# A change to a kernel

A Trainium2 kernel in raw Bass. Each change is traced through the code before it is run; then its result is given, and at the end why.

## The inputs

From the reference program:

~~~python
D_MODEL = 2048
BATCH = 1
SEQ = 256
DEPTH = 1
CHUNK = 64
N_MIXERS = 3
HEAD_DIM = 64
ROPE_THETA = 10000.0
MAX_START_FRAME = 4096
RMS_EPS = 1e-6
SUBLN_EPS = 1e-5
MASK_VALUE = -1e30
SWA_WINDOW = 128
SWA_WINDOW_CHUNKS = SWA_WINDOW // CHUNK
SWA_Q_HEADS = D_MODEL // HEAD_DIM
SWA_KV_HEADS = 8
SWA_GROUP = SWA_Q_HEADS // SWA_KV_HEADS
DIFF_HEADS = D_MODEL // (2 * HEAD_DIM)
DIFF_Q_BLOCK = 128
RWKV_HEAD = 64
RWKV_HEADS = D_MODEL // RWKV_HEAD
RWKV_DECAY_LORA = 96
RWKV_AAA_LORA = 96
RWKV_GATE_LORA = 256
RWKV_LNX_EPS = 64e-5
FFN_HIDDEN = ((8 * D_MODEL // 3 + 255) // 256) * 256
N_SWA_LAYERS = (DEPTH + N_MIXERS - 1) // N_MIXERS
N_DIFF_LAYERS = (DEPTH + N_MIXERS - 2) // N_MIXERS
N_RWKV_LAYERS = DEPTH // N_MIXERS
kernel_name = "hybrid_swa_diff_rwkv7_adaln_sandwich"
~~~

The reference program's inputs, by name, type and shape:

~~~text
x: float32 [1, 256, 2048]
c: float32 [1, 2048]
positions: int32 [1, 256]
mod_w: float32 [1, 2048, 12288]
mod_b: float32 [1, 12288]
norm_g: float32 [1, 4, 2048]
ffn_w_in: float32 [1, 2048, 11264]
ffn_w_out: float32 [1, 5632, 2048]
swa_w_qkv: float32 [1, 2048, 3072]
swa_w_o: float32 [1, 2048, 2048]
swa_sinks: float32 [1, 32]
diff_w_qkv: float32 [0, 2048, 6144]
diff_w_o: float32 [0, 2048, 2048]
diff_lambda: float32 [0, 4, 64]
diff_subln_g: float32 [0, 128]
rwkv_mu: float32 [0, 6, 2048]
rwkv_w_rkv: float32 [0, 3, 2048, 2048]
rwkv_w_o: float32 [0, 2048, 2048]
rwkv_w0: float32 [0, 2048]
rwkv_w1: float32 [0, 2048, 96]
rwkv_w2: float32 [0, 96, 2048]
rwkv_a0: float32 [0, 2048]
rwkv_a1: float32 [0, 2048, 96]
rwkv_a2: float32 [0, 96, 2048]
rwkv_g1: float32 [0, 2048, 256]
rwkv_g2: float32 [0, 256, 2048]
rwkv_k_k: float32 [0, 2048]
rwkv_k_a: float32 [0, 2048]
rwkv_r_k: float32 [0, 32, 64]
rwkv_lnx_g: float32 [0, 2048]
rwkv_lnx_b: float32 [0, 2048]
~~~

## The kernel

This version passes the check below. Parts that the changes do not touch are left out, as marked.

~~~python
from contextlib import ExitStack
import concourse.bass as bass
from concourse import mybir
P = 128
F32 = mybir.dt.float32
F32R = mybir.dt.float32r
I32 = mybir.dt.int32
ACT = mybir.ActivationFunctionType
ALU = mybir.AluOpType
AX = mybir.AxisListType
D = 2048
T = 256
HB = T // P
KT = D // P
N = 512
# ... lines 16 to 18 left out
CHUNK = 64
# ... lines 20 to 25 left out
SCALE = float(HD) ** -0.5
RMS_EPS = 1e-6
WP = 4
WRING = 4
SRING = 2
MHALF = D // 2
MPN = 8
# ... lines 33 to 36 left out
G_F2 = G_F1 + 2 * WP * FB
# ... lines 38 to 41 left out
def after(q, s, n=1):
    return q + (s + n) // 4, (s + n) % 4
def build(nc, x, crow, cT, mod_h, pos, invf, mod_w, modbT, gT, w_qkv, w_o, sinks, w_in, w_out, out):
    with ExitStack() as ctx:
        def sb(name, shape, dt=F32):
            return ctx.enter_context(nc.sbuf_tensor(name, shape, dt))
        def sem(name):
            return ctx.enter_context(nc.semaphore(name))
# ... lines 50 to 56 stand in the diff
        ident = sb("ident", [P, P])
        ones = sb("ones", [P, P])
        gcol = sb("gcol", [P, 4, KT])
        mbias = sb("mbias", [P, 6 * KT])
        modT = sb("modT", [P, 6 * KT])
        acol = sb("acol", [P, KT])
        vcol = sb("vcol", [P, KT])
# ... lines 64 to 69 left out
        rstd = sb("rstd", [P, 8])
# ... lines 71 to 75 left out
        base = (nc.sbuf_base + 31) // 32 * 32
# ... lines 77 to 88 left out
        oThi = at("oThi", 0, [P, KT, T], F32R)
        oTlo = at("oTlo", 16, [P, KT, T], F32R)
# ... lines 91 to 101 left out
        whi_in = at("whi_in", 0, [P, 2, WP, N], F32R)
        wlo_in = at("wlo_in", 16, [P, 2, WP, N], F32R)
        y = at("y", 32, [P, HB, D])
        x1 = at("x1", 48, [P, HB, D])
# ... lines 106 to 108 left out
        hf = at("hf", 76, [P, 2, 4 * P])
# ... lines 110 to 114 left out
        ps = ctx.enter_context(nc.psum_tensor("ps", [P, 8, N], F32))
# ... lines 116 to 118 left out
        w_loaded = [sem(f"w_loaded{s}") for s in range(WRING)]
        hi_done, lo_half, lo_done = sem("hi_done"), sem("lo_half"), sem("lo_done")
        pe_done = sem("pe_done")
        m_loaded = [sem(f"m_loaded{s}") for s in range(MRING)]
        g_loaded = [sem(f"g_loaded{s}") for s in range(GRING)]
        gate_loaded = [sem(f"gate_loaded{s}") for s in range(2)]
        acc_step = sem("acc_step")
        cz_zero, g_step, g_evac, reduced, mod_added = (
            sem(n) for n in ("cz_zero", "g_step", "g_evac", "reduced", "mod_added"))
        cb_in, g_in, gain_in, cb_pe = sem("cb_in"), sem("g_in"), sem("gain_in"), sem("cb_pe")
        c_in, k_in, x_in, x1_in = sem("c_in"), sem("k_in"), sem("x_in"), sem("x1_in")
        consts = sem("consts")
        id_zero, id_done = sem("id_zero"), sem("id_done")
        silu_c = sem("silu_c")
        setup = sem("setup")
        sines = sem("sines")
        tables = sem("tables")
        xsq, xms, xrs, xn, xt, nT_done = (sem(n) for n in ("xsq", "xms", "xrs", "xn", "xt", "nT_done"))
        a1, hf_done, hhi_done, h_ready = (sem(n) for n in ("a1", "hf_done", "hhi_done", "h_ready"))
        half_done, half_evac = sem("half_done"), sem("half_evac")
        rope_a, rope_b, rope_c = sem("rope_a"), sem("rope_b"), sem("rope_c")
        zeros, v_shift = sem("zeros"), sem("v_shift")
        qk_pe, qT_done, kT_done = sem("qk_pe"), sem("qT_done"), sem("kT_done")
        sc_pe, rmax, m_ready, es_sum, es_done = (
            sem(n) for n in ("sc_pe", "rmax", "m_ready", "es_sum", "es_done"))
        p_exp, den_sum, r_ready, p_act = (
            sem(n) for n in ("p_exp", "den_sum", "r_ready", "p_act"))
        pt_pe, pt_act = sem("pt_pe"), sem("pt_act")
        pv_pe, oThi_done, oT_ready = sem("pv_pe"), sem("oThi_done"), sem("oT_ready")
# ... lines 148 to 154 stand in the diff
        gk_hi, gk_lo = sem("gk_hi"), sem("gk_lo")
        y2_bank, y2sq, y2sum, y2ms, y2rs, y2_step, y2_pool, y2_gated, y2_scaled, stored = (
            sem(n) for n in ("y2_bank", "y2sq", "y2sum", "y2ms", "y2rs", "y2_step", "y2_pool", "y2_gated", "y2_scaled", "stored"))
        def vector_of(k):
            return MOD_ORDER[k // MPN]
        def done_of(n):
            return MPN * (MOD_ORDER.index(n) if isinstance(n, int) and n < GT_F else n - 8)
        def split_of(q, s):
            g = 4 * q + s if isinstance(q, int) else 0
# ... lines 164 to 171 stand in the diff
        block = ctx.enter_context(nc.Block())
        @block.sync
        def _(sp):
            def load_w(q, s, src, first=False):
                if not first:
                    for done in (hi_done, lo_done):
                        sp.wait_ge(done, 4 * q + s - 3)
                sp.dma_start(raw[:, s], src).then_inc(w_loaded[s], 16)
            def load_g(n, j):
                p = GP * n + j
                if p >= GRING:
                    sp.wait_ge(g_step, p - GRING + 1)
                sp.dma_start(graw[p % GRING], mod_h[n, j]).then_inc(g_loaded[p % GRING], 16)
            def load_m(n, j):
                if not (isinstance(n, int) and n == 4 and j < 4):
                    sp.wait_ge(acc_step, done_of(n) + j - 3)
                f, half = piece_of(j)
                src = mod_w[bass.ds(4 * (n - 4 if isinstance(n, int) and n < 8 else n - 8) + f, 1), :,
                            half * MHALF:(half + 1) * MHALF]
                sp.dma_start(mraw[:, j % 4], src.rearrange("a p k -> p (a k)")).then_inc(m_loaded[j % 4], 16)
            def block_src(w, r, col):
                return w[bass.ds(col, 1), r].rearrange("a p t n -> p (a t) n")
            sp.dma_start(ccol[:, :], cT).then_inc(c_in, 16)
            sp.dma_start(cb[0:1, :], crow).then_inc(cb_in, 16)
            def load_first_w(g):
                load_w(g // 4, g % 4, block_src(w_qkv, g // 3, (NB, NB + 1, 0)[g % 3]), first=g < 4)
            def load_block(g):
                if g < 24:
                    src = block_src(w_qkv, g % 4, g // 4 - 2)
                elif g < 40:
                    n, k = WO_ORDER[g - 24]
                    src = block_src(w_o, k, n)
                elif g < 56:
                    c, r = F_FIRST[g - 40]
                    src = block_src(w_in, r, (0, FB, 1, FB + 1)[c])
                else:
                    src = block_src(w_in, g - 56, 2)
                load_w(g // 4, g % 4, src)
            def load_mods(m, count):
                for k in range(m, m + count):
                    load_m(vector_of(k), k % MPN)
# ... lines 213 to 278 left out
            load_mods(76, 1)
            load_block(37)
            load_mods(77, 2)
            sp.wait_ge(oT_ready, 8)
# ... lines 283 to 319 stand in the diff
                        col = FB + i if u == 0 else i + 1
                        load_w(11 + 2 * i + u, s, block_src(w_in, s, col))
                        if with_mod:
                            for j in F_MOD[4 * u + s]:
                                load_m(GT_F - 2 + i, j)
            with sp.Fori(2, 6) as i:
                f1_ahead(i, True)
            with sp.Fori(6, FB - 1) as i:
# ... lines 328 to 330 left out
            with sp.Fori(0, FT // 4) as i:
                for s in range(4):
                    src = w_out.rearrange("(k s p) (a n) -> s p k a n", p=P, s=4, n=N)[s][:, bass.ds(i, 1)]
                    load_w(G_F2 // 4 + i, s, src)
            for b, e, done, count in ((0, 0, y2_step, 1), (0, 1, y2_step, 2), (0, 2, y2_step, 3), (0, 3, y2_step, 4),
                                      (1, 0, y2_step, 5), (1, 1, y2_step, 6), (1, 3, y2_pool, 1), (1, 2, y2_step, 7)):
                sp.wait_ge(done, count)
                cs = slice(e * N, (e + 1) * N)
                sp.dma_start(out[b * P:(b + 1) * P, cs], x1[:, b, cs]).then_inc(stored, 16)
            sp.wait_ge(stored, 16 * NB * HB)
        @block.scalar
        def _(act):
            A = nc.scalar.activation
            def hi(q, s):
                act.wait_ge(w_loaded[s], 16 * (q + 1))
                g = 4 * q + s
                if not isinstance(g, int):
# ... lines 348 to 353 stand in the diff
                act.dma_start(x0[:, b], x[b * P:(b + 1) * P, :]).then_inc(x_in, 16)
            act.dma_start(gcol[:], gT).then_inc(gain_in, 16)
            for dst, src in ((posi, pos), (freq, invf), (sinkp, sinks)):
                act.dma_start(dst[:], src).then_inc(k_in, 16)
            act.wait_ge(c_in, 16)
            act.wait_ge(cz_zero, 1)
            A(ccz[:, :, 0], ccol[:, :], ACT.Silu).then_inc(silu_c, 1)
            for e in range(NB):
                act.wait_ge(cb_pe, e + 1)
                A(cb[:, e * N:(e + 1) * N], ps[:, e], ACT.Silu).then_inc(silu_c, 1)
            act.wait_ge(x_in, 32)
            for b in range(HB):
                A(nT[:, 8 * b:8 * b + 8].rearrange("p k t -> p (k t)"), x0[:, b], ACT.Square,
                  accum_out=ssq[:, b, 0:1]).then_inc(xsq, 1)
            for b in range(HB):
                act.wait_ge(xrs, b + 1)
                A(x0[:, b], x0[:, b], ACT.Copy, scale=rstd[:, b:b + 1]).then_inc(xn, 1)
            def sums_out(n):
# ... lines 372 to 375 left out
                A(sums[:, n % 2], ps[:, 6 + n % 2], ACT.Copy).then_inc(g_evac, 1)
            for b in range(HB):
                for r in range(4):
                    act.wait_ge(xt, 4 * b + r + 1)
                    A(nT[:, 4 * r:4 * r + 4, b * P:(b + 1) * P],
                      ps[:, X_BANKS[4 * b + r]].rearrange("p (k t) -> p k t", t=P), ACT.Copy).then_inc(nT_done, 1)
            def half_ready(sig, count, q, b):
                if b == 0:
                    act.wait_ge(sig, count)
                else:
                    act.wait_ge(pe_done, 4 * q + 4)
            sums_out(0)
            for c in range(4):
                act.wait_ge(hf_done, c + 1)
                A(hThi[:, 4 * c:4 * c + 4], nT[:, 4 * c:4 * c + 4], ACT.Copy).then_inc(hhi_done, 1)
# ... lines 391 to 394 left out
                if c == 0:
                    act.wait_ge(setup, SETUP_ANGLES)
                    A(ropeC[:, :, 0:HALF], ropeC[:, :, 0:HALF], ACT.Sin).then_inc(sines, 1)
                    A(ropeS[:, :, HALF:], ropeS[:, :, HALF:], ACT.Sin).then_inc(sines, 1)
            for e, dst in enumerate((qs, vr, qs)):
                for b in range(HB):
                    act.wait_ge(half_done if b == 0 else pe_done, e + 1 if b == 0 else 10 + e)
                    if e == 2 and b == 0:
                        act.wait_ge(rope_c, 1)
                    A(dst[:, b], ps[:, 2 * e + b], ACT.Copy).then_inc(half_evac, 1)
# ... lines 405 to 411 left out
            def probs(i, x):
                act.wait_ge(m_ready, 2 * i + x + 1)
                for u in range(2):
                    for t in range(4):
                        k = keys_of(x, t)
                        p = A(pS[:, x, u, t, 0:k], ps[:, 2 + 2 * x + u, t * P:t * P + k], ACT.Exp,
                              bias=negm[:, x, u, t:t + 1], scale=SCALE, accum_out=den[:, x, u, t:t + 1])
                p.then_inc(p_exp, 1)
                act.wait_ge(es_sum, 2 * i + x + 1)
                A(esink[:, x], esink[:, x], ACT.Exp).then_inc(es_done, 1)
# ... lines 422 to 428 left out
            def pT_out(i):
                for x in range(2):
                    for u in range(2):
                        act.wait_ge(pt_pe, 4 * i + 2 * x + u + 1)
                        A(pT[:, x, u], ps[:, 2 + 2 * x + u], ACT.Copy).then_inc(pt_act, 1)
            def kT_out():
                for e in range(2):
                    act.wait_ge(qk_pe, e + 1)
                    A(kT[:, 2 * e:2 * e + 2].rearrange("p a t -> p (a t)"), ps[:, 4 + e],
                      ACT.Copy).then_inc(kT_done, 1)
# ... lines 439 to 450 left out
            def evac_q(i, b):
# ... lines 452 to 454 left out
                A(qs[:, b], ps[:, b], ACT.Copy).then_inc(half_evac, 1)
# ... lines 456 to 482 left out
            def copy_y(w, bank):
                for b in range(HB):
                    if b == 0:
                        act.wait_ge(half_done, 7 + w)
                    else:
                        act.wait_ge(pe_done, (32, 33, 36)[w])
                    A(y[:, b, w * N:(w + 1) * N], ps[:, bank + b], ACT.Copy).then_inc(half_evac, 1)
# ... lines 490 to 513 left out
            def grow_evac(rnd, b0, n0):
                for e in range(2):
                    act.wait_ge(diag_pe, n0 + 2 * rnd + e + 1)
                    A(grow[:, bass.ds((2 * rnd + e) * N, N)], ps[:, b0 + e],
                      ACT.Copy).then_inc(grow_done, 1)
# ... lines 519 to 534 left out
            def squares_y3(b):
                half_ready(half_done, 10, 9, b)
                A(y[:, b, 3 * N:], ps[:, b], ACT.Square, accum_out=ssq[:, b, 3:4]).then_inc(ysq, 1)
            def squares_x1(b):
                for e in range(4):
# ... lines 540 to 582 stand in the diff
            act.wait_ge(f3_done, 1)
            A(hThi[:, 12:16], nq3[:, :, :], ACT.Copy).then_inc(h3_hi, 1)
            hi(13, 0)
            hi(13, 1)
            for b in range(HB):
                act.wait_ge(f_half if b == 0 else pe_done, 53 if b else 1)
                A(sg[:, b], ps[:, b], ACT.Silu).then_inc(silu_done, 1)
            hi(13, 2)
            hi(13, 3)
            act.wait_ge(gu_done, 2)
            for b in range(HB):
                act.wait_ge(f_half if b == 0 else pe_done, 55 if b else 3)
                A(sg[:, b], ps[:, 4 + b], ACT.Silu).then_inc(silu_done, 1)
            act.wait_ge(gu_pe, 1)
            A(guT[:, 0:4, 0:P], ps[:, 2].rearrange("p (k t) -> p k t", t=P), ACT.Copy).then_inc(guT_done, 1)
            hi(14, 0)
            def f1(i, tail):
                q = 10 + 2 * i
                for u in range(2):
                    for s in range(4):
# ... lines 603 to 605 left out
                        if u == 0 and s == 1:
                            act.wait_ge(gu_pe, 2 * i - 1)
                            A(guT[:, bass.ds(4 * i - 4, 4), 0:P],
                              ps[:, 6].rearrange("p (k t) -> p k t", t=P), ACT.Copy).then_inc(guT_done, 1)
                        if u == 0 and s == 3:
                            act.wait_ge(gu_done, 2 * i)
                            for b in range(HB):
                                half_ready(f_half, 2 * i + 1, q, b)
                                A(sg[:, b], ps[:, b], ACT.Silu).then_inc(silu_done, 1)
                        if tail and u == 1 and s in (0, 2):
                            grow_evac(s // 2, 4, 4)
            def gk(i, s):
                act.wait_ge(pe_done, G_F2 + 4 * i + s - 3)
                if isinstance(i, int) and i == 0 and s == 0:
                    act.wait_ge(guT_done, 2 * (FB - 1))
                A(hThi[:, s], guT[:, bass.ds(4 * i + s, 1)].rearrange("p k t -> p (k t)"),
                  ACT.Copy).then_inc(gk_hi, 1)
# ... lines 623 to 626 left out
            A(guT[:, 4 * FB - 4:4 * FB, 0:P], ps[:, 6].rearrange("p (k t) -> p k t", t=P),
              ACT.Copy).then_inc(guT_done, 1)
            q2 = G_F2 // 4
            def f2(i, end=False):
                for s in range(4):
                    if s < 3:
                        gk(i, s + 1)
                        hi(*after(q2 + i, s))
                    elif not end:
                        gk(i + 1, 0)
                        hi(*after(q2 + i, s))
# ... lines 638 to 642 left out
            for n in range(HB * NB):
                act.wait_ge(y2_bank, n + 1)
                A(guT[:, 2 * n:2 * n + 2].rearrange("p k t -> p (k t)"), ps[:, n], ACT.Square,
                  accum_out=ssq[:, n // NB, n % NB:n % NB + 1]).then_inc(y2sq, 1)
            act.wait_ge(y2rs, 2)
            act.wait_ge(y2_gated, 8)
            A(gated(1, 3), gated(1, 3), ACT.Copy, scale=rstd[:, 5:6]).then_inc(y2_scaled, 1)
# ... lines 650 to 659 stand in the diff
                f, half = piece_of(j)
                done = done_of(n)
                dst = modT[:, bass.ds(4 * n + f, 1)]
                dve.wait_ge(m_loaded[j % 4], 16 * (done // 4 + j // 4 + 1))
                if half:
                    dve.wait_ge(acc_step, done + j - 1)
                V.tensor_tensor_reduce(mraw[:, j % 4], mraw[:, j % 4], cb[:, half * MHALF:(half + 1) * MHALF],
                                       1.0, dst if half else mbias[:, bass.ds(4 * n + f, 1)],
                                       ALU.mult, ALU.add, dst).then_inc(acc_step, 1)
            count = [0]
            def link(ins):
                count[0] += 1
                ins.then_inc(setup, 1)
                dve.wait_ge(setup, count[0])
# ... lines 674 to 676 left out
            def lo_of(g):
                lo(g // 4, g % 4)
            def mods(m, count):
                for k in range(m, m + count):
                    mod(vector_of(k), k % MPN)
# ... lines 682 to 685 left out
            V.tensor_scalar(stat[:, 12:14], ssq[:, :, 0], 1.0 / D, RMS_EPS, ALU.mult, ALU.add).then_inc(xms, 1)
            def modulate(c):
                ks = slice(4 * c, 4 * c + 4)
                dve.wait_ge(reduced, c + 1)
                V.tensor_tensor(modT[:, ks], ps[:, 6 + c % 2, 0:4], mbias[:, ks], ALU.add).then_inc(mod_added, 1)
                dve.wait_ge(acc_step, MPN * (c + 1))
# ... lines 692 to 695 left out
                for k in range(4 * c, 4 * c + 4):
                    ins = V.tensor_scalar(nT[:, k], nT[:, k], acol[:, k:k + 1], modT[:, k:k + 1],
                                          ALU.mult, ALU.add)
                ins.then_inc(hf_done, 1)
            def h_lo(c):
                dve.wait_ge(hhi_done, c + 1)
                V.tensor_tensor(hTlo[:, 4 * c:4 * c + 4], nT[:, 4 * c:4 * c + 4],
                                hThi[:, 4 * c:4 * c + 4].bitcast(F32), ALU.subtract).then_inc(h_ready, 1)
# ... lines 704 to 796 left out
            def gate_mod(c):
                bank = (6, 7, 6, 0)[c]
# ... lines 799 to 877 left out
            V.tensor_tensor(vcol[:, :], modT[:, 2 * KT:3 * KT], gcol[:, 1], ALU.mult).then_inc(vc, 1)
# ... lines 879 to 881 left out
            lo_of(34)
            mods(75, 2)
            lo_of(35)
            mods(77, 1)
            lo_of(36)
            mods(78, 1)
            def gate(cols, count):
                dve.wait_ge(grow_done, count)
# ... lines 890 to 892 left out
            def z_last(b):
                dve.wait_ge(ysq, 7 + b)
                V.tensor_tensor(y[:, b, 3 * N:], ps[:, b], grow[:, 3 * N:], ALU.mult).then_inc(z_done, 1)
            def norm_y(b):
                dve.wait_ge(ysq, 7 + b)
                V.tensor_scalar(stat[:, 6 + b:7 + b], ssq[:, b, 3:4], 1.0 / D, stat[:, 4 + b:5 + b], ALU.mult,
                                ALU.add).then_inc(yms, 1)
            def residual(b):
                dve.wait_ge(z_done, 3 + b)
                dve.wait_ge(yrs, 2 * b + 1)
                for e in range(4):
# ... lines 904 to 910 stand in the diff
                V.tensor_scalar(stat[:, 8 + b:9 + b], stat[:, b:b + 1], 1.0 / D, RMS_EPS, ALU.mult,
# ... lines 912 to 918 stand in the diff
            def h2_mod(n):
# ... lines 920 to 926 stand in the diff
                                          ps[:, H2_BANKS[n], t * P:(t + 1) * P],
                                          acol[:, k:k + 1], modT[:, 3 * KT + k:3 * KT + k + 1],
                                          ALU.mult, ALU.add)
                ins.then_inc(hf2, 1)
            def h2_lo(n):
                b, r = n // 4, n % 4
                dve.wait_ge(hhi2, n + 1 - n // 4)
                V.tensor_tensor(hTlo[:, 4 * r:4 * r + 4, b * P:(b + 1) * P],
                                hf[:, n % 2].rearrange("p (k t) -> p k t", t=P),
                                hThi[:, 4 * r:4 * r + 4, b * P:(b + 1) * P].bitcast(F32),
                                ALU.subtract).then_inc(h2_ready, 1)
            lo_of(37)
            mods(79, 1)
            dve.wait_ge(half_evac, 16)
            dve.wait_ge(ysq, 4)
            gate(slice(0, 2 * N), 4)
            lo(9, 2)
            dve.wait_ge(ysq, 6)
            gate(slice(2 * N, 3 * N), 4)
            V.tensor_reduce(stat[:, 12:14], ssq[:, :, 0:3], AX.X, ALU.add).then_inc(ychain, 1)
            dve.wait_ge(ychain, 1)
            V.tensor_scalar(stat[:, 4:6], stat[:, 12:14], 1.0 / D, RMS_EPS, ALU.mult, ALU.add).then_inc(ychain, 1)
            dve.wait_ge(ychain, 2)
            lo(9, 3)
            dve.wait_ge(acc_step, MPN * 10)
            V.scalar_tensor_tensor(acol[:, 0:12], modT[:, 4 * KT:4 * KT + 12], 1.0, gcol[:, 2, 0:12], ALU.add,
# ... lines 953 to 975 stand in the diff
                V.scalar_tensor_tensor(acol[:, 12:16], modT[:, 4 * KT + 12:5 * KT], 1.0, gcol[:, 2, 12:16], ALU.add,
                                       ALU.mult).then_inc(a2, 1)
                dve.wait_ge(nq_done, 2)
                dve.wait_ge(a2, 2)
                for t in range(4):
                    k = 12 + t
                    ins = V.tensor_scalar(nq3[:, t], nq3[:, t], acol[:, k:k + 1], modT[:, 3 * KT + k:3 * KT + k + 1],
                                          ALU.mult, ALU.add)
                ins.then_inc(f3_done, 1)
            def gu_of(i, bank, half, done):
                for b in range(HB):
# ... lines 987 to 1000 stand in the diff
            lo_of(55)
            dve.wait_ge(gu_pe, 2)
            V.tensor_copy(guT[:, 0:4, P:2 * P], ps[:, 3].rearrange("p (k t) -> p k t", t=P)).then_inc(guT_done, 1)
            lo_of(56)
            gu_of(1, 6, 4, 56)
            def f1(i, with_mod, tail):
                q = 10 + 2 * i
                for u in range(2):
                    for s in range(4):
                        if tail and u == 1 and s == 3:
                            gk_low(0, 0)
                        lo(*after(q + u, s))
# ... lines 1013 to 1019 left out
                for b in range(HB):
                    if b == 0:
                        dve.wait_ge(f_half, 2 * i + 2)
                    else:
                        dve.wait_ge(pe_done, 4 * (q + 1) + 4)
                    dve.wait_ge(silu_done, 2 * i + b + 1)
                    V.tensor_tensor(gu[:, b], sg[:, b], ps[:, 2 + b], ALU.mult).then_inc(gu_done, 1)
            def gk_low(i, s):
                dve.wait_ge(gk_hi, 4 * i + s + 1)
                V.tensor_tensor(hTlo[:, s], guT[:, bass.ds(4 * i + s, 1)].rearrange("p k t -> p (k t)"),
                                hThi[:, s].bitcast(F32), ALU.subtract).then_inc(gk_lo, 1)
            for i in range(2, 6):
                f1(i, True, False)
            dve.wait_ge(acc_step, MPN * 16)
            dve.wait_ge(diag_done, 2)
            V.tensor_tensor(vcol[:, :], modT[:, 5 * KT:6 * KT], gcol[:, 3], ALU.mult).then_inc(vc, 1)
# ... lines 1036 to 1065 left out
            def out_y2(b, e):
                cs = slice(e * N, (e + 1) * N)
                dve.wait_ge(y2rs, b + 1)
                dve.wait_ge(y2_gated, GATED_ORDER.index((b, e)) + 1)
# ... lines 1070 to 1082 left out
        def _(pool):
            G = nc.gpsimd
            def inv_root(dst, src, done):
                G.tensor_tensor(dst, src, mhalf[:, :], ALU.pow).then_inc(done, 1)
            G.memset(ident[:, :], 0.0).then_inc(id_zero, 1)
# ... lines 1088 to 1120 left out
            pool.wait_ge(vc, 1)
            diagonals(diag1, 0)
            pool.wait_ge(diag_pe, 2)
            diagonals(diag1, 1)
            def rstds(n):
# ... lines 1126 to 1144 stand in the diff
            pool.wait_ge(diag_pe, 6)
            diagonals(diag3, 1)
            pool.wait_ge(y2ms, 1)
            inv_root(rstd[:, 4:5], stat[:, 10:11], y2rs)
            pool.wait_ge(y2ms, 2)
            inv_root(rstd[:, 5:6], stat[:, 11:12], y2rs)
            pool.wait_ge(y2_scaled, 1)
            G.tensor_tensor(x1[:, 1, 3 * N:], x1[:, 1, 3 * N:], gated(1, 3), ALU.add).then_inc(y2_pool, 1)
        @block.tensor
        def _(pe):
            mm = nc.tensor.matmul
            def split_ready(q, s, part):
                if part == 0:
                    pe.wait_ge(hi_done, 4 * q + s + 1)
                    pe.wait_ge(lo_half, 4 * q + s + 1)
                else:
                    pe.wait_ge(lo_done, 4 * q + s + 1)
            def three(dst, hi, lo, q, s, n, start, stop):
                high, low = split_of(q, s)
# ... lines 1164 to 1175 stand in the diff
                        last = three(ps[:, bank + b], hT[:, k, b * P:(b + 1) * P], lT[:, k, b * P:(b + 1) * P],
# ... lines 1177 to 1183 stand in the diff
            def sums(n, js):
                for j in js:
                    p = GP * n + j
                    pe.wait_ge(g_loaded[p % GRING], 16 * (p // GRING + 1))
                    if n >= 2 and j == 0:
                        pe.wait_ge(mod_added, n - 1)
                    for t in range(4):
                        last = mm(ps[32 * t:32 * t + 32, 6 + n % 2], ccz[:, 4 * j + t],
                                  graw[p % GRING][:, t * N:(t + 1) * N], start=j == 0, stop=j == GP - 1)
                    last.then_inc(g_step, 1)
            def columns(n, bank=None):
                pe.wait_ge(g_evac, n + 1)
                if bank is None:
                    bank = 6 + n % 2
# ... lines 1198 to 1200 left out
                for f in range(4):
                    last = mm(ps[:, bank, f:f + 1], acc[:, n % 2, f * P:(f + 1) * P], ones[:, 0:1],
                              start=True, stop=True)
                last.then_inc(reduced, 1)
            def gate_sums(p):
# ... lines 1206 to 1209 left out
                for t in range(4):
                    last = mm(ps[32 * t:32 * t + 32, 6 + n % 2], ccz[:, 4 * j + t],
                              graw[(1, 3)[p % 2]][:, t * N:(t + 1) * N], start=j == 0, stop=j == GP - 1)
                last.then_inc(g_step, 1)
            pe.wait_ge(consts, 1)
            pe.wait_ge(cb_in, 16)
            for e in range(NB):
                mm(ps[:, e], ones[0:1, :], cb[0:1, e * N:(e + 1) * N], start=True, stop=True).then_inc(cb_pe, 1)
# ... lines 1218 to 1221 left out
            for b in range(HB):
                pe.wait_ge(xn, b + 1)
                for r in range(4):
                    if 4 * b + r >= 6:
                        pe.wait_ge(nT_done, 4 * b + r - 5)
                    for t in range(4):
                        last = turn(ps[:, X_BANKS[4 * b + r], t * P:(t + 1) * P], x0[:, b, (4 * r + t) * P:(4 * r + t + 1) * P])
                    last.then_inc(xt, 1)
# ... lines 1230 to 1243 left out
            def p_turn(i):
                for x in range(2):
                    for u in range(2):
                        pe.wait_ge(p_act, 4 * i + 2 * x + u + 1)
                        for t in range(4):
                            last = turn(ps[:, 2 + 2 * x + u, t * P:(t + 1) * P], pS[:, x, u, t])
                        last.then_inc(pt_pe, 1)
            def k_turn():
                pe.wait_ge(rope_c, 1)
                pe.wait_ge(half_evac, 6)
                for i in range(4):
                    for b in range(HB):
                        last = turn(ps[:, 4 + i // 2, (2 * (i % 2) + b) * P:(2 * (i % 2) + b + 1) * P],
                                    kr[:, b, i * P:(i + 1) * P])
                    if i % 2:
                        last.then_inc(qk_pe, 1)
            def q_turn(i):
# ... lines 1261 to 1263 left out
                for pr in range(4):
                    for b in range(HB):
                        last = turn(ps[:, 2 + pr // 2, (2 * (pr % 2) + b) * P:(2 * (pr % 2) + b + 1) * P],
                                    qr[:, b, pr * P:(pr + 1) * P])
                    if pr % 2:
                        last.then_inc(qk_pe, 1)
            def scores(i):
# ... lines 1271 to 1275 left out
                for x in range(2):
                    for y2 in range(2):
                        c = 2 * x + y2
                        keys = slice(max(c - 1, 0) * CHUNK, (c + 1) * CHUNK)
                        for w in range(2):
                            for u in range(2):
                                rows = slice(u * HD, (u + 1) * HD)
                                t = 2 * y2 + w
                                last = mm(ps[:, 2 + 2 * x + u, t * P:t * P + keys.stop - keys.start],
                                          qT[rows, c, 2 * w:2 * w + 2].rearrange("p m q -> p (m q)"),
                                          kT[rows, i, keys], start=True, stop=True)
                    last.then_inc(sc_pe, 1)
            def outputs(i):
# ... lines 1289 to 1291 left out
                for x in range(2):
                    for y2 in range(2):
                        c = 2 * x + y2
                        for u in range(2):
                            cols = slice((2 * i + u) * HD, (2 * i + u + 1) * HD)
                            o = ps[u * HD:(u + 1) * HD, 4 + x].rearrange("p (m t) -> p m t", m=4)
                            v = (vr[0:CHUNK, 0, cols], vr[:, 0, cols], vS[:, cols], vr[:, 1, cols])[c]
                            rows = slice(0, CHUNK if c == 0 else P)
                            last = mm(o[:, :, y2 * CHUNK:(y2 + 1) * CHUNK], v,
                                      pT[rows, x, u, y2 * 256:(y2 + 1) * 256], start=True, stop=True)
                    last.then_inc(pv_pe, 1)
            def q_block(g, halves=(0, 1)):
# ... lines 1304 to 1317 stand in the diff
            gate_sums(17)
            q_block(13, (0,))
            k_turn()
            q_block(13, (1,))
# ... lines 1322 to 1376 left out
            o_block(26, (1,))
            o_block(27)
            o_block(28)
            o_block(29, (0,))
            p_turn(3)
            o_block(29, (1,))
            outputs(3)
            o_block(30)
            o_block(31)
            def spread(src, rnd, bank, n0):
                pe.wait_ge(diag_done, n0 // 2 + rnd + 1)
                for e in range(2):
                    for k in range(4):
                        t = mm(ps[:, bank + e, k * P:(k + 1) * P], ones[:, :], src[:, 4 * e + k],
                               start=True, stop=True)
                    t.then_inc(diag_pe, 1)
            o_block(32)
            o_block(33)
            spread(diag1, 0, 4, 0)
            o_block(34)
            pe.wait_ge(half_evac, 14)
            spread(diag1, 1, 6, 0)
# ... lines 1399 to 1422 stand in the diff
                    for t in range(4):
                        last = turn(ps[:, bank + b, t * P:(t + 1) * P], gu[:, b, t * P:(t + 1) * P])
                    last.then_inc(gu_pe, 1)
            for b in range(HB):
# ... lines 1427 to 1434 stand in the diff
                c, r = F_FIRST[g - 40]
                if r == 3:
                    pe.wait_ge(h3_ready, 1)
                project(g // 4, r, hThi, hTlo, 2 * c, f_half, slot=g % 4)
# ... lines 1439 to 1441 left out
            def f1(i, tail):
                q = 10 + 2 * i
                for s in range(4):
                    project(q, s, hThi, hTlo, 0, f_half, (silu_done, 2 * i - 1))
                    if s == 1:
                        gu_turn(i)
                for s in range(4):
                    project(q + 1, s, hThi, hTlo, 2, f_half, (gu_done, 2 * i - 1))
# ... lines 1450 to 1458 left out
            def f2(i, first, end):
# ... lines 1460 to 1462 left out
                def part(s, b):
                    tok = slice(b * P, (b + 1) * P)
                    for n in range(NB):
# ... lines 1466 to 1475 left out
                        last = three(ps[:, 4 * b + n], hThi[:, s, tok], hTlo[:, s, tok], G_F2 // 4 + i, s, n,
                                     first and s == 0, end and s == 3)
                        if end and s == 3:
                            last.then_inc(y2_bank, 1)
                    return last
                for s in range(2 if end else 4):
                    hidden_ready(s)
                    for b in range(HB):
                        last = part(s, b)
                    last.then_inc(pe_done, 1)
# ... lines 1486 to 1492 left out
            with pe.Fori(1, FT // 4 - 1) as i:
                f2(i, False, False)
            f2(FT // 4 - 1, False, True)
SETUP_ANGLES = 17
# ... lines 1497 to 1509 stand in the diff
    from concourse import mybir as mb
    from concourse.bass_utils import run_bass_kernel_spmd as run
    def cols(a):
        return np.ascontiguousarray(a.reshape(-1, P).T)
    def blocks(w):
        a = np.asarray(w)[0]
        a = a.reshape(KT // WP, WP, P, a.shape[1] // N, N).transpose(3, 0, 2, 1, 4)
# ... lines 1517 to 1526 left out
    w_qkv[..., :D] = w_qkv[..., rows]
    w_o = np.asarray(inputs["swa_w_o"])[:, rows]
    arrays = {
        "x": x,
        "crow": np.ascontiguousarray(np.asarray(inputs["c"]).reshape(1, D)),
# ... lines 1532 to 1555 left out
~~~

## The check

Each version is built for the chip and then run in the instruction-level simulator with its race detector on. The run must end, and the outputs must be finite and agree with the reference within bounds. A version can fail by a data race, a semaphore race, a deadlock, NaN or inf, wrong values, a read of memory that it has not written, or a refusal by the build. The simulator fills memory that was never written with NaN and refuses most reads of bytes that still belong to an earlier tile.

## Change 1, to the kernel above

~~~diff
--- before.py
+++ after.py
@@ -50,7 +50,10 @@
         raw = sb("raw", [P, WRING, WP, N])
         whi = sb("whi", [P, SRING, WP, N], F32R)
         wlo = sb("wlo", [P, SRING, WP, N], F32R)
+        mbase = (nc.sbuf_base + 31) // 32 * 32
         mraw = sb("mraw", [P, MRING, MHALF])
+        whi_m, wlo_m = (nc.alloc_sbuf_tensor_at(n, [P, WP, N], F32R, offset=mbase + u * WP * N * 4)[:, :, :]
+                        for u, n in enumerate(("whi_m", "wlo_m")))
         cb = sb("cb", [P, D])
         hThi = sb("hThi", [P, KT, T], F32R)
         hTlo = sb("hTlo", [P, KT, T], F32R)
@@ -148,7 +151,7 @@
         vc, diag_done, diag_pe, grow_done = sem("vc"), sem("diag_done"), sem("diag_pe"), sem("grow_done")
         ysq, ychain, yms, yrs, z_done = sem("ysq"), sem("ychain"), sem("yms"), sem("yrs"), sem("z_done")
         x1_done, x1sq, n2_act, n2_dve, n2_pe, hf2_act = (sem(n) for n in ("x1_done", "x1sq", "n2_act", "n2_dve", "n2_pe", "hf2_act"))
-        hf2, hhi2, h2_ready, h2p_ready, a2 = (sem(n) for n in ("hf2", "hhi2", "h2_ready", "h2p_ready", "a2"))
+        hf2, hhi2, h2_ready, a2 = (sem(n) for n in ("hf2", "hhi2", "h2_ready", "a2"))
         nq_done, f3_done, h3_hi, h3_ready = sem("nq_done"), sem("f3_done"), sem("h3_hi"), sem("h3_ready")
         f_half, silu_done, gu_done, gu_pe, guT_done = (
             sem(n) for n in ("f_half", "silu_done", "gu_done", "gu_pe", "guT_done"))
@@ -164,8 +167,10 @@
             if g in (36, 37):
                 e = slice(8 * (g - 36), 8 * (g - 35))
                 return [t[:, e].rearrange("p (w a) t -> p w (a t)", w=WP) for t in (hThi, hTlo)]
-            if g in (42, 43):
-                return whi_in[:, g - 42], wlo_in[:, g - 42]
+            if g == 40:
+                return whi_m, wlo_m
+            if g in (41, 42, 43):
+                return ((whi[:, 0], wlo[:, 0]), (whi[:, 1], wlo[:, 1]), (whi_in[:, 0], wlo_in[:, 0]))[g - 41]
             return whi[:, s % 2], wlo[:, s % 2]
         def piece_of(j):
             return 2 * (j // 4) + j % 2, j // 2 % 2
@@ -283,37 +288,23 @@
             for b in range(HB):
                 sp.dma_start(x1[:, b], x[b * P:(b + 1) * P, :]).then_inc(x1_in, 16)
             load_block(38)
-            load_mods(79, 2)
-            load_block(39)
-            load_mods(81, 1)
-            load_block(40)
-            load_mods(82, 1)
-            load_block(41)
-            load_mods(83, 1)
-            load_block(42)
-            load_block(43)
-            load_block(44)
-            load_block(45)
-            load_block(46)
-            load_block(47)
+            load_mods(79, 1)
+            for g in range(39, 48):
+                load_block(g)
+            sp.wait_ge(pe_done, 41)
+            load_mods(80, 4)
             load_block(48)
             load_mods(84, 2)
             load_block(49)
             load_mods(86, 2)
             load_block(50)
-            load_mods(88, 2)
+            load_mods(88, 3)
             load_block(51)
-            load_mods(90, 2)
+            load_mods(91, 2)
             load_block(52)
-            load_mods(92, 2)
-            load_block(53)
-            load_mods(94, 2)
-            load_block(54)
-            load_block(55)
-            load_block(56)
-            load_block(57)
-            load_block(58)
-            load_block(59)
+            load_mods(93, 3)
+            for g in range(53, 60):
+                load_block(g)
             def f1_ahead(i, with_mod):
                 for u in range(2):
                     for s in range(4):
@@ -348,6 +339,8 @@
                     act.wait_ge(pe_done, g - 1)
                 elif g >= SRING:
                     act.wait_ge(pe_done, PE_FREES.get(g, g - 1))
+                if isinstance(g, int) and g == 40:
+                    act.wait_ge(acc_step, MPN * 10)
                 A(split_of(q, s)[0], raw[:, s], ACT.Copy).then_inc(hi_done, 1)
             act.dma_start(mbias[:], modbT).then_inc(g_in, 16)
             for b in range(HB):
@@ -540,43 +533,49 @@
                     cs = slice(e * N, (e + 1) * N)
                     act.wait_ge(x1_done, 4 * b + e + 1)
                     A(y[:, b, cs], x1[:, b, cs], ACT.Square, accum_out=ssq[:, b, e:e + 1]).then_inc(x1sq, 1)
+            def h2_mod_act(n):
+                b, r = n // 4, n % 4
+                act.wait_ge(n2_pe, n + 1)
+                if n > 1:
+                    act.wait_ge(h2_ready, 1 if n == 2 else 4)
+                for t in range(4):
+                    k = 4 * r + t
+                    ins = A(hf[:, n % 2, t * P:(t + 1) * P], ps[:, H2_BANKS[n], t * P:(t + 1) * P], ACT.Identity,
+                            bias=modT[:, 3 * KT + k:3 * KT + k + 1], scale=acol[:, k:k + 1])
+                ins.then_inc(hf2_act, 1)
             def h2_hi(n):
                 b, r = n // 4, n % 4
-                hf4 = hf[:, n % 2]
-                if r < 2:
-                    act.wait_ge(hf2, 2 * b + r + 1)
+                if n in MOD_DVE:
+                    act.wait_ge(hf2, MOD_DVE.index(n) + 1)
                 else:
-                    act.wait_ge(n2_pe, n + 1)
-                    act.wait_ge(h2_ready, n // 2)
-                    for t in range(4):
-                        k = 4 * r + t
-                        ins = A(hf4[:, t * P:(t + 1) * P], ps[:, H2_BANKS[n], t * P:(t + 1) * P], ACT.Identity,
-                                bias=modT[:, 3 * KT + k:3 * KT + k + 1], scale=acol[:, k:k + 1])
-                    ins.then_inc(hf2_act, 1)
-                    act.wait_ge(hf2_act, b + 1)
+                    act.wait_ge(hf2_act, MOD_ACT.index(n) + 1)
                 act.wait_ge(pe_done, 39 + r // 2)
                 A(hThi[:, 4 * r:4 * r + 4, b * P:(b + 1) * P],
-                  hf4.rearrange("p (k t) -> p k t", t=P), ACT.Copy).then_inc(hhi2, 1)
+                  hf[:, n % 2].rearrange("p (k t) -> p k t", t=P), ACT.Copy).then_inc(hhi2, 1)
             def nq_out(b):
                 act.wait_ge(n2_pe, 4 * b + 4)
                 A(nq3[:, :, b * P:(b + 1) * P], ps[:, H2_BANKS[4 * b + 3]].rearrange("p (k t) -> p k t", t=P),
                   ACT.Copy).then_inc(nq_done, 1)
+            hi(10, 0)
             squares_y3(0)
-            hi(10, 0)
+            hi(10, 1)
             squares_x1(0)
+            hi(10, 2)
+            h2_mod_act(1)
             h2_hi(0)
-            hi(10, 1)
+            squares_y3(1)
             h2_hi(1)
-            squares_y3(1)
+            h2_mod_act(2)
             h2_hi(2)
-            hi(10, 2)
+            squares_x1(1)
+            hi(10, 3)
+            act.wait_ge(yrs, 4)
+            A(y[:, 1, D // 2:], x1[:, 1, D // 2:], ACT.Copy, scale=rstd[:, 3:4]).then_inc(n2_act, 1)
             nq_out(0)
-            hi(10, 3)
-            squares_x1(1)
-            act.wait_ge(yrs, 4)
-            A(y[:, 1, 0:D // 2], x1[:, 1, 0:D // 2], ACT.Copy, scale=rstd[:, 3:4]).then_inc(n2_act, 1)
-            for n in range(4, 7):
-                h2_hi(n)
+            h2_hi(4)
+            h2_hi(5)
+            h2_mod_act(6)
+            h2_hi(6)
             nq_out(1)
             for g in range(44, 52):
                 hi(g // 4, g % 4)
@@ -650,10 +649,10 @@
         @block.vector
         def _(dve):
             V = nc.vector
-            def lo(q, s):
+            def lo(q, s, parts=(0, 1)):
                 dve.wait_ge(hi_done, 4 * q + s + 1)
                 high, low = split_of(q, s)
-                for k, done in ((slice(0, 2), lo_half), (slice(2, 4), lo_done)):
+                for k, done in [((slice(0, 2), lo_half), (slice(2, 4), lo_done))[e] for e in parts]:
                     V.tensor_tensor(low[:, k], raw[:, s, k], high[:, k].bitcast(F32),
                                     ALU.subtract).then_inc(done, 1)
             def mod(n, j):
@@ -904,7 +903,10 @@
                     cs = slice(e * N, (e + 1) * N)
                     V.scalar_tensor_tensor(x1[:, b, cs], y[:, b, cs], rstd[:, b:b + 1], x1[:, b, cs], ALU.mult,
                                            ALU.add).then_inc(x1_done, 1)
-                lo(10, 3 if b else 0)
+                if b:
+                    h2_lo(2)
+                else:
+                    lo(10, 1)
                 dve.wait_ge(x1sq, 4 * b + 4)
                 V.tensor_reduce(stat[:, b:b + 1], ssq[:, b], AX.X, ALU.add).then_inc(ychain, 1)
                 dve.wait_ge(ychain, 3 + b)
@@ -912,7 +914,7 @@
                                 ALU.add).then_inc(yms, 1)
             def norm_x1(b):
                 dve.wait_ge(yrs, 2 * b + 2)
-                for e in range(b, 2):
+                for e in range(2 - b):
                     cs = slice(e * D // 2, (e + 1) * D // 2)
                     V.tensor_scalar(y[:, b, cs], x1[:, b, cs], rstd[:, 2 + b:3 + b], None,
                                     ALU.mult).then_inc(n2_dve, 1)
@@ -920,7 +922,7 @@
                 b, r = n // 4, n % 4
                 dve.wait_ge(n2_pe, n + 1)
                 if n >= 4:
-                    dve.wait_ge(h2p_ready if n % 2 else h2_ready, 1 if n % 2 else 2)
+                    dve.wait_ge(h2_ready, (3, 2)[n - 4])
                 for t in range(4):
                     k = 4 * r + t
                     ins = V.tensor_scalar(hf[:, n % 2, t * P:(t + 1) * P],
@@ -953,23 +955,26 @@
                                    ALU.mult).then_inc(a2, 1)
             dve.wait_ge(x1_in, 32)
             dve.wait_ge(a2, 1)
+            lo(10, 0)
             norm_y(0)
             z_last(0)
             residual(0)
             norm_x1(0)
             h2_mod(0)
-            h2_mod(1)
+            lo(10, 2, (0,))
             h2_lo(0)
-            lo(10, 1)
             norm_y(1)
-            h2_lo(2)
             z_last(1)
-            lo(10, 2)
+            h2_lo(1)
             residual(1)
+            lo(10, 2, (1,))
             norm_x1(1)
+            lo(10, 3, (0,))
             h2_mod(4)
+            lo(10, 3, (1,))
+            h2_lo(4)
             h2_mod(5)
-            h2_lo(4)
+            h2_lo(5)
             h2_lo(6)
             def modulate_last():
                 dve.wait_ge(acc_step, MPN * 12)
@@ -987,14 +992,16 @@
                     dve.wait_ge(f_half if b == 0 else pe_done, done if b else half)
                     dve.wait_ge(silu_done, 2 * i + b + 1)
                     V.tensor_tensor(gu[:, b], sg[:, b], ps[:, bank + b], ALU.mult).then_inc(gu_done, 1)
-            for g in range(44, 52):
+            for g, m, count in ((44, 80, 2), (45, 82, 2), (46, 84, 2), (47, 86, 2), (48, 88, 3), (49, 91, 2),
+                                (50, 93, 3)):
                 lo_of(g)
-                mods(2 * g - 8, 2)
+                mods(m, count)
             modulate_last()
-            lo_of(52)
+            lo_of(51)
             dve.wait_ge(h3_hi, 1)
             V.tensor_tensor(hTlo[:, 12:16], nq3[:, :, :], hThi[:, 12:16].bitcast(F32),
                             ALU.subtract).then_inc(h3_ready, 1)
+            lo_of(52)
             lo_of(53)
             lo_of(54)
             gu_of(0, 2, 2, 54)
@@ -1126,19 +1133,10 @@
                 pool.wait_ge(yms, n + 1)
                 dst, src = n % 2 * 2 + n // 2, 6 + n % 2 * 2 + n // 2
                 inv_root(rstd[:, dst:dst + 1], stat[:, src:src + 1], yrs)
-            def h2_lo(n):
-                b, r = n // 4, n % 4
-                pool.wait_ge(hhi2, n + 1 - n // 4)
-                G.tensor_tensor(hTlo[:, 4 * r:4 * r + 4, b * P:(b + 1) * P],
-                                hf[:, n % 2].rearrange("p (k t) -> p k t", t=P),
-                                hThi[:, 4 * r:4 * r + 4, b * P:(b + 1) * P].bitcast(F32),
-                                ALU.subtract).then_inc(h2p_ready, 1)
             rstds(0)
             rstds(1)
             rstds(2)
-            h2_lo(1)
             rstds(3)
-            h2_lo(5)
             pool.wait_ge(lo_done, 4 * (10 + 2 * (FB - 1)) + 4)
             pool.wait_ge(vc, 2)
             diagonals(diag3, 0)
@@ -1164,12 +1162,13 @@
                 mm(dst, hi, high[:, n], start=start, stop=False)
                 mm(dst, hi, low[:, n], start=False, stop=False)
                 return mm(dst, lo, high[:, n], start=False, stop=stop)
-            def project(q, s, hT, lT, bank, half_sig, bank_free=None, slot=None, halves=(0, 1), ends=(0, 3)):
+            def project(q, s, hT, lT, bank, half_sig, bank_free=None, slot=None, halves=(0, 1), ends=(0, 3),
+                        tiles=range(WP)):
                 r = s if slot is None else slot
                 for b in halves:
                     if s == ends[0] and bank_free is not None:
                         pe.wait_ge(bank_free[0], bank_free[1] + b)
-                    for t in range(WP):
+                    for t in tiles:
                         if b == halves[0] and t % 2 == 0:
                             split_ready(q, r, t // 2)
                         k = WP * s + t
@@ -1177,7 +1176,7 @@
                                      q, r, t, s == ends[0] and t == 0, s == ends[1] and t == WP - 1)
                     if s == ends[1] and b == 0:
                         last.then_inc(half_sig, 1)
-                if 1 in halves:
+                if 1 in halves and WP - 1 in tiles:
                     last.then_inc(pe_done, 1)
             def turn(dst, src):
                 return nc.tensor.transpose(dst, src, ident[:, :])
@@ -1304,14 +1303,15 @@
                 i = g // 4 - 3
                 project(g // 4, g % 4, hThi, hTlo, 0, half_done, (half_evac, 1 if i == 0 else 5 + 2 * i),
                         halves=halves)
-            def o_block(g, halves=(0, 1), ends=(0, 3)):
+            def o_block(g, halves=(0, 1), ends=(0, 3), tiles=range(WP)):
                 n, k = WO_ORDER[g - 24]
                 pe.wait_ge(oT_ready, 2 * k + 2)
                 bank = (6, 0, 2, 0)[n]
                 if n < 2 and k == 0:
                     pe.wait_ge(mod_added, 7 + n)
                 free = ((g_evac, 7), (half_evac, 11), (pt_act, 13), (half_evac, 15))[n]
-                project(g // 4, k, oThi, oTlo, bank, half_done, free, slot=g % 4, halves=halves, ends=ends)
+                project(g // 4, k, oThi, oTlo, bank, half_done, free, slot=g % 4, halves=halves, ends=ends,
+                        tiles=tiles)
             q_block(12, (0,))
             gate_sums(16)
             q_block(12, (1,))
@@ -1399,24 +1399,27 @@
             o_block(35)
             for g in (36, 37, 38, 39):
                 o_block(g, (0,))
-            for g in (38, 39, 36, 37):
-                o_block(g, (1,), (2, 1))
-            def norm_turn(b):
-                for r in range(4):
-                    if b == 1 and r < 2:
+            def norm_turn(b, rs):
+                for r in rs:
+                    if b == 1 and r >= 2:
                         pe.wait_ge(n2_act, 1)
                     else:
                         pe.wait_ge(n2_dve, r // 2 + 1 if b == 0 else 3)
-                    bank = H2_BANKS[4 * b + r]
+                    n = 4 * b + r
                     if b == 1:
-                        pe.wait_ge((hf2, hf2, hf2_act, nq_done)[r], (1, 2, 1, 1)[r])
+                        pe.wait_ge((hf2, hf2_act, hf2_act, nq_done)[r], (1, 1, 2, 1)[r])
                     for t in range(4):
                         k = 4 * r + t
-                        last = turn(ps[:, bank, t * P:(t + 1) * P], y[:, b, k * P:(k + 1) * P])
+                        last = turn(ps[:, H2_BANKS[n], t * P:(t + 1) * P], y[:, b, k * P:(k + 1) * P])
                     last.then_inc(n2_pe, 1)
+            for g in (38, 39, 36):
+                o_block(g, (1,), (2, 1))
+            o_block(37, (1,), (2, 1), tiles=(0,))
             pe.wait_ge(grow_done, 4)
             pe.wait_ge(half_evac, 18)
-            norm_turn(0)
+            norm_turn(0, (0, 1))
+            o_block(37, (1,), (2, 1), tiles=(1, 2, 3))
+            norm_turn(0, (2, 3))
             def gu_turn(i, bank=6):
                 for b in range(HB):
                     pe.wait_ge(gu_done, 2 * (i - 1) + b + 1)
@@ -1427,8 +1430,8 @@
                 for g in range(40, 44):
                     c, r = F_FIRST[g - 40]
                     if b == 0 and g == 43:
-                        norm_turn(1)
-                    pe.wait_ge(h2p_ready if r == 1 else h2_ready, b + 1 if r == 1 else 2 * b + r // 2 + 1)
+                        norm_turn(1, range(4))
+                    pe.wait_ge(h2_ready, 3 * b + r + 1)
                     project(10, r, hThi, hTlo, 2 * c, f_half, slot=g % 4, halves=(b,))
             pe.wait_ge(nq_done, 2)
             for g in range(44, 56):
@@ -1497,13 +1500,14 @@
 MOD_ORDER = [4, 5, 6, 7, 12, 13, 14, 16, 17, 18, 15, 19]
 F_FIRST = [(0, 0), (0, 1), (0, 2), (1, 0), (1, 1), (1, 2), (2, 0), (2, 1), (2, 2), (3, 0), (3, 1), (3, 2)]
 F_FIRST += [(0, 3), (1, 3), (2, 3), (3, 3)]
-PE_FREES = {36: 24, 37: 24, 38: 35, 39: 36, 40: 37, 41: 38, 42: 40, 43: 40, 44: 41, 45: 42}
+PE_FREES = {36: 24, 37: 24, 38: 35, 39: 36, 40: 35, 41: 37, 42: 38, 43: 40, 44: 42, 45: 43}
 WO_ORDER = [(0, 0), (0, 1), (1, 0), (1, 1), (0, 2), (1, 2), (2, 0), (0, 3), (1, 3)]
 WO_ORDER += [(2, 1), (2, 2), (2, 3), (3, 0), (3, 1), (3, 2), (3, 3)]
 GATED_ORDER = [(0, 0), (0, 1), (0, 2), (0, 3), (1, 0), (1, 1), (1, 2), (1, 3)]
 X_BANKS = (0, 1, 2, 3, 4, 5, 0, 1)
 F_MOD = [(0, 1), (2,), (3,), (4, 5), (6,), (7,), (), ()]
 H2_BANKS = [4, 5, 6, 7, 4, 5, 6, 7]
+MOD_DVE, MOD_ACT = (0, 4, 5), (1, 2, 6)
 def kernel(**inputs):
     import numpy as np
     import concourse.bacc as bacc
~~~

### Trace

1. Hunks in order.
- `whi_m`, `wlo_m` are placed over `mraw` at `mbase`.
- Semaphore `h2p_ready` is removed.
- `split_of`: 40 uses the `mraw` alias, 41 `whi[:, 0]`, 42 `whi[:, 1]`, 43 `whi_in[:, 0]`.
- Sync: blocks 39..47 load, then a `pe_done` 41 wait, then mod pieces 80..95 regrouped.
- `hi`: g 40 waits `acc_step` 80.
- Scalar: `h2_mod_act` is split from `h2_hi`, the order changes, and `n2_act` covers the upper half of `y[:, 1]`.
- Vector: `lo` gains `parts`; `residual` calls `h2_lo(2)` or `lo(10, 1)`; `norm_x1(1)` writes the lower half; the `h2_mod` waits, the order and the mod groups change.
- GpSimd `h2_lo` is removed.
- Tensor: `tiles` argument; `norm_turn(0)` is cut into block 37; new `h2_ready` counts.
- `PE_FREES`, `MOD_DVE`, `MOD_ACT`.

2. Does the alias fit? Each half is 4·512·4 = 8192 bytes per partition, 16384 together. `mraw` is indexed `j % 4` with rows of 1024 fp32, so four slots span 16384 bytes. The `MRING` line is left out. `raw`, `whi` and `wlo` before it are multiples of 8 KiB. No space is added.

3. Is the alias overwritten while in use? `hi(10, 0)` waits `acc_step` 80, so pieces 0..79 have been reduced, each after its `m_loaded` wait. `lo(10, 0)` writes `wlo_m` after `hi_done` 41. Both names are written before the tensor engine reads them under `split_ready`. The half-1 order 38, 39, 36, 37 gives `pe_done` 37, 38, 39, 40. With `tiles=(0,)`, `WP - 1 in tiles` is false, so block 37 increments once. Half 1 of block 40 gives 41, and `sp.wait_ge(pe_done, 41)` stands before `load_mods(80, 4)`. Each `mraw` slot is refilled by DMA before `mod` reads it.

4. `PE_FREES` against the last reader of each slot.
- 41 reuses `whi[:, 0]` of block 38: 37 is right.
- 42 reuses block 39's slot: 38.
- 43 writes `whi_in` at offset 0 over `oThi`, whose last reader is block 37: 40.
- 44 follows block 41: 42.
- 45 follows block 42: 43.
- 46 takes the default 45, which is block 44.
All six agree.

5. Accumulation in block 37. `WO_ORDER` gives (3, 1), so half 1 writes bank 1. The group starts at k=2, t=0 and stops at k=1, t=3. The inserted transposes write banks 4 and 5. The Trainium skill, page "PSUM — Partial Sum Buffer", states that a clearing matmul clears bits only in its own bank, so the open sum in bank 1 survives. Banks 4 and 5 are guarded by `grow_done` 4 and `half_evac` 18, still waited before the first turn. The scalar sequence from `hi(10, 0)` on holds no `half_evac` or `grow_done` increment, so neither depends on `pe_done` 40.

6. `h2_ready` now has one producer. The vector order is `h2_lo` 0, 1, 2, 4, 5, 6, giving counts 1..6. The tensor wait `3 * b + r + 1` yields 1, 2, 3, 1 for b=0 and 4, 5, 6, 4 for b=1, with r = 0, 1, 2, 0. `hhi2` follows the same order, and `n + 1 - n // 4` yields 1, 2, 3, 4, 5, 6.

7. Reuse of `hf`.
- Slot 0: n=2 waits `h2_ready` 1, n=4 waits 3, n=6 waits 4, each the preceding `h2_lo` on that slot, which itself waited for the `h2_hi` read.
- Slot 1: n=5 waits 2, which is `h2_lo(1)`.
- `h2_hi` waits `hf2` 1, 2, 3 for n = 0, 4, 5 and `hf2_act` 1, 2, 3 for n = 1, 2, 6, so the same-engine read after write carries a semaphore.
- `h2_mod_act(1)` reads `acol` through the chain `a2` 1, `n2_dve` 1, `n2_pe` 2, and `modT` after the `acc_step` 80 wait on its own queue.
What else shares offset 76 is left out.

8. `hThi` holds the splits of 36 (tiles 0:8) and 37 (8:16). `pe_done >= 39 + r // 2` protects r=0,1 with block 36 and r=2 with block 37. `hTlo` follows through `hhi2`.

9. Banks 4..7, second round. Their readers are `h2_mod(0)`, `h2_mod_act(1)`, `h2_mod_act(2)`, `nq_out(0)`; the waits `(hf2, hf2_act, hf2_act, nq_done)` at `(1, 1, 2, 1)` match. For b=1, r<2 reads columns 0:1024 from `n2_dve` 3, and r>=2 reads 1024:2048 from `n2_act` 1. Both writers wait `yrs` 4, which follows `x1sq` 8. Bank 1 is rewritten after `h2_ready` 4, behind the `z_done` 4 wait. Block 46 takes banks 4 and 5 after `h2_ready` 6.

10. Is there a cycle in the reordered stretch?
- `hi(10, 0)`: load 40 needs `lo_done` 37, and piece 79 is loaded before block 39. Met.
- `residual(0)` calls `lo(10, 1)`, needing `hi(10, 1)`, which needs `pe_done` 37 and stands before `squares_x1(0)`. Met.
- `n2_dve` 1 releases turns r=0,1; `n2_pe` 2 releases `h2_mod_act(1)`; `hi(10, 2)` ahead of it needs `pe_done` 38 and `lo_done` 39. Met.
- `h2_lo(0)` needs `h2_hi(0)` (`hf2` 1, `pe_done` 39). `norm_y(1)` needs `squares_y3(1)` at `pe_done` 40, reached right after those turns.
- `h2_lo(2)` inside `residual(1)` comes after `x1_done` 8; `h2_hi(2)` needs only `n2_pe` 3 and `h2_ready` 1.
- Block 42, half 0, needs `lo_done` 43, issued after `residual(1)`, which needs nothing later from the tensor engine.
- `norm_turn(1)` needs `n2_act` and `nq_done` 1, both ahead of `h2_hi(4)`.
The chain runs through.

11. `lo_half` and `lo_done` each still rise in the order 41, 42, 43, 44. The reload of `raw[:, 2]` for block 46 waits `lo_done` 43, the later of the two vector reads. The skill page "DVE: scalar operands, raw-bit mode, write accounting and state across instructions" calls that queue in-order.

12. Sync against vector, pieces 80..95. Piece k waits `acc_step` k−3 and block g waits `lo_done` g−3.
- Block 47 needs 44, from `lo(10, 3, (1,))`.
- Block 48 needs `lo_of(44)`, which precedes `mods(80, 2)`.
- Pieces 88..90 need 87, so piece 86 after `lo_of(47)`; block 47 is already loaded.
- Pieces 93..95 need 92, so piece 91 after `lo_of(49)`.
The counts 2+2+2+2+3+2+3 make 16, reaching the 96 of `modulate_last`. `hi` of 51 needs `pe_done` 50, which needs `lo_of(49)` only; then come `f3_done`, `h3_hi`, `h3_ready`, which block 52 first requires.

13. Removed GpSimd block: its `hhi2` waits guarded only its own subtraction. The following `diagonals(diag3, 0)` keeps its `lo_done` and `vc` waits.

14. No step reached a fault. The riskiest new access is the write of `whi_m` and `wlo_m` over `mraw` and the refill afterwards, closed by `act.wait_ge(acc_step, MPN * 10)` and `sp.wait_ge(pe_done, 41)`. The remaining doubt lies in the placements left out. The version is expected to pass.

Verdict before the run: it passes the check (chance of passing: 80 in 100).

### Result

The version passed the check. It also gave the right result on a Trainium2 chip.

## Why change 1 passed

A near version failed with a data race:

~~~text
RaceCondition: Single-core race (core 0)
READ(raw) without proper synchronization with prior op WRITE(raw) that updates w_loaded0 to 192, but this READ only waited on w_loaded0 >= 176. The prior op is SDMA packets on HWDGE queue of SP (qSPDynamicHW) engines 0,1,2,3,4,5,6,7,8,9,10,11,12,13,14,15 (#144 on engine 0).
Prior Instruction I-407 :  SP DMACopy wait:S[lo_done]>=41 out=[dt.float32@raw_set:[[8192, 128], [1, 2048]]] in=[dt.float32@in_w_in_set+11796480:[[2048, 128], [1, 2048]]] queue=qSPDynamicHW mode=Copy oob_is_err=True cce_op=AluOpType.bypass single_packet=False ant_dge_precooked=True  update:S[w_loaded0]+=16
[cut]
~~~

From that version to this one (the hunks that bear on the fault; 4 others are left out):

~~~diff
--- before.py
+++ after.py
@@ -557,7 +557,7 @@
                 A(nq3[:, :, b * P:(b + 1) * P], ps[:, H2_BANKS[4 * b + 3]].rearrange("p (k t) -> p k t", t=P),
                   ACT.Copy).then_inc(nq_done, 1)
+            hi(10, 0)
+            squares_y3(0)
             hi(10, 1)
-            squares_y3(0)
-            hi(10, 0)
             squares_x1(0)
             hi(10, 2)
@@ -907,5 +907,5 @@
                     h2_lo(2)
                 else:
-                    lo(10, 0)
+                    lo(10, 1)
                 dve.wait_ge(x1sq, 4 * b + 4)
                 V.tensor_reduce(stat[:, b:b + 1], ssq[:, b], AX.X, ALU.add).then_inc(ychain, 1)
@@ -956,5 +956,5 @@
             dve.wait_ge(x1_in, 32)
             dve.wait_ge(a2, 1)
-            lo(10, 1)
+            lo(10, 0)
             norm_y(0)
             z_last(0)
~~~

The weight ring is guarded by counts alone. `load_w` refills `raw[:, s]` after `sp.wait_ge(done, 4 * q + s - 3)` on `hi_done` and `lo_done`. For block 44 (slot 0) that count is 41, which means "block 40 has been read" only if `hi` and `lo` increment in block order. This rule comes from the code.

The change keeps that order. Scalar issues `hi(10, 0)` before `hi(10, 1)`. Vector runs `lo(10, 0)` first, then `lo(10, 1)` inside `residual(0)`. The split calls for `lo(10, 2)` and `lo(10, 3)` still give 43 and 44 on both `lo_half` and `lo_done`.

The near version swapped both pairs. There `lo(10, 1)` ran first and raised `lo_done` to 41, while `lo(10, 0)` was still to come inside `residual(0)`. The message shows the result: I-407 waits `lo_done`>=41 and raises `w_loaded0` to 192 (16·12, block 44). The read was ordered only after 176 (16·11, block 40).

The message does not name the read; it is likely `lo(10, 0)`. `hi(10, 0)` had already finished, because `lo(10, 1)` waits `hi_done` 42, which in that order is its increment. On a chip, the low part of block 40 could be formed from block 44's weights (not run).

The trace in hindsight. Step 11 decided it: `lo_done` rises 41, 42, 43, 44 in block order. It tested the reload for block 46, not block 44, and step 14 ranked the alias above this ordering.

Step 5, "no `half_evac` or `grow_done` increment", is false: `f1` later calls `grow_evac(s // 2, 4, 4)`, which increments `grow_done`.

Step 10, "`h2_hi(2)` needs only `n2_pe` 3 and `h2_ready` 1", is false: it waits `hf2_act` 2 and `pe_done` 40, and the quoted waits belong to `h2_mod_act(2)`.

Steps 2 (`MRING`), 4 (units of `at`), 5 (`half_evac` 18) and 7 (offset 76) rested on left-out lines. The pass shows no detected fault there, and the chip run was right.

To carry over. When calls that increment a shared counting semaphore are reordered or split, list which block produces each count and confirm that the ring's refill wait (here count g−3 for block g) is met by the last reader of that very slot.
